# A change to a kernel

A Trainium2 kernel in Tile. Each change is traced through the code before it is run; then its result is given, and at the end why.

## The inputs

From the reference program:

~~~python
D_MODEL = 1024
BATCH = 1
SEQ = 256
DEPTH = 1
N_META = 16
DN_HEADS = 4
DN_HEAD_DIM = 128
DN_WIDTH = DN_HEADS * DN_HEAD_DIM
DN_CONV = 4
DN_CHUNK = 64
SB_HEADS = 8
SB_HEAD_DIM = 64
SB_WIDTH = SB_HEADS * SB_HEAD_DIM
SB_BLOCK = 128
N_BRANCH = 2
IN_COLS = 4 * DN_WIDTH + 2 * DN_HEADS + 3 * SB_WIDTH + N_BRANCH * D_MODEL
SPLIT_POINTS = [3 * DN_WIDTH, 4 * DN_WIDTH, 4 * DN_WIDTH + DN_HEADS, 4 * DN_WIDTH + 2 * DN_HEADS,
                4 * DN_WIDTH + 2 * DN_HEADS + 3 * SB_WIDTH]
COL_DN_V0 = 2 * DN_WIDTH
COL_SB_V0 = 4 * DN_WIDTH + 2 * DN_HEADS + 2 * SB_WIDTH
N_GROUPS = 4
EXPERTS_PER_GROUP = 8
TOP_K_IN_GROUP = 2
EXPERT_FF = 256
DEEPNORM_ALPHA = (2.0 * DEPTH) ** 0.25
DEEPNORM_BETA = (8.0 * DEPTH) ** -0.25
LN_EPS = 1e-5
RMS_EPS = 1e-6
DEPTH_2 = 2
N_MIXERS = 3
N_HEADS = 8
HEAD_DIM = D_MODEL // N_HEADS
ROT_DIM = HEAD_DIM // 4
ROPE_THETA = 500000.0
MOBA_BLOCK = 256
MOBA_TOPK = 3
Q_CHUNK = 16
POOL_WINDOWS = (2, 4, 8, 16)
CONV_WIDTH = 3
def setup_inputs(seed=0):
    out = dict(first_inputs(seed))
    for name, value in second_inputs(seed + 1).items():
        if name != "x":
            out[name + "_2"] = value
    return out
def setup_inputs(seed=0):
    import zlib
    import numpy as np
    out = dict(_drawn_inputs(seed))
    spreads = {}
    factors = {'b_gate': 8.0,
     'dn_norm_g': 7.009,
     'router_group_b': 8.0,
     'router_expert_b': 8.0,
     'norm_mix_2': 4.647,
     'norm_final_2': 22.976,
     'norm_mlp_2': 7.479,
     'pool_scale_2': 8.0}
    for name, (base, spread) in spreads.items():
        noise = np.random.default_rng([zlib.crc32(name.encode()), seed]).standard_normal(out[name].shape)
        drawn = base * np.exp(spread * noise) if base else spread * noise
        out[name] = __import__('jax').numpy.asarray(drawn.astype(out[name].dtype))
    for name, factor in factors.items():
        out[name] = (out[name] * factor).astype(out[name].dtype)
    return out
~~~

## The kernel

This version passes the check below. Parts that the changes do not touch are left out, as marked.

~~~python
from contextlib import ExitStack
import numpy as np
import concourse.bass as bass
import concourse.tile as tile
from concourse import mybir
from concourse.bass import ds
from concourse._compat import with_exitstack
F32 = mybir.dt.float32
F32R = mybir.dt.float32r
I32 = mybir.dt.int32
AF = mybir.ActivationFunctionType
OP = mybir.AluOpType
AX = mybir.AxisListType
PSUM = bass.MemoryType.PSUM
D = 1024
SEQ = 256
META = 16
T = META + SEQ
H = 4
# ... lines 20 to 30 stand in the diff
WINDOWS = (2, 4, 8, 16)
def _consts():
    p = np.arange(128)
    i = p[None, :]
    j = p[:, None]
    parts = {}
    parts["ident"] = np.eye(128)
    parts["ones"] = np.ones((128, 128))
    parts["strict"] = np.where(i > j, 1.0, 0.0)
    tri = np.where(i <= j, 0.0, NEG)
    parts["causal"] = np.concatenate([tri, np.zeros((128, 128)), tri], axis=1)
    parts["iota"] = np.broadcast_to(np.arange(32.0) - 1000.0, (128, 32))
    parts["iota8"] = np.broadcast_to(np.arange(8.0), (128, 8))
    parts["rev4"] = np.broadcast_to(4.0 - np.arange(4.0), (128, 4))
    parts["eid"] = np.broadcast_to(np.concatenate([np.arange(32) // 4, np.arange(32) % 4]).astype(float), (128, 64))
    fr = np.float32(500000.0) ** (-np.arange(0, 32, 2, dtype=np.float32) / np.float32(32.0))
    parts["freq"] = np.broadcast_to(fr[None].astype(np.float32), (128, 16))
    parts["nincl"] = np.where(i >= j, 0.0, NEG)
    for s in (1, 2, 4, 8, 16, 32, 64):
        same = (i // (2 * s)) == (j // (2 * s))
# ... lines 51 to 69 left out
    parts["hmask"] = (np.arange(4)[None, :] == j // 32).astype(float)
    off, o = {}, 0
    for n, a in parts.items():
        off[n] = (o, a.shape[1])
        o += a.shape[1]
    arr = np.concatenate([np.asarray(a, np.float32) for a in parts.values()], axis=1)
    return np.ascontiguousarray(arr), off
_CARR, _COFF = _consts()
_NPERM = _COFF["nincl"][0]
def _pool_matrix():
    t = np.arange(SEQ)
    m = np.zeros((128, 4, 272), np.float32)
    for g, w in enumerate(WINDOWS):
        cnt = np.minimum(t + 1, w).astype(np.float32)
        inside = (t[:, None] <= t[None, :]) & (t[:, None] > t[None, :] - w)
        f = np.where(inside, np.float32(1.0) / cnt[None, :], 0.0) - np.eye(SEQ)
# ... lines 86 to 98 left out
_VCOLS = {}
# ... lines 100 to 116 left out
def host_arrays(inp):
# ... lines 118 to 123 left out
    dnh = np.zeros((128, 2), np.float32)
# ... lines 125 to 135 left out
    a["pos"] = np.ascontiguousarray(f["positions_2"].reshape(2, 128).T)
# ... lines 137 to 158 left out
    ab = np.zeros((1024, 36), np.float32)
# ... lines 160 to 167 left out
    wexp = np.empty((8, 12, 128, 4, 512), np.float32)
    wexp[:, :8, :, :, :256] = gt.transpose(0, 2, 3, 1, 4)
    wexp[:, :8, :, :, 256:] = up.transpose(0, 2, 3, 1, 4)
    dn = f["expert_w_down"][0].reshape(8, 4, 2, 128, 2, 512)
    wexp[:, 8:] = dn.transpose(0, 4, 2, 3, 1, 5).reshape(8, 4, 128, 4, 512)
    a["wexp"] = wexp
# ... lines 174 to 179 left out
        return np.concatenate(o, axis=0)
    pw = f["pool_w_2"][0].reshape(4, 2, 128, 2, 128).transpose(2, 0, 3, 1, 4).reshape(1, 128, 2048)
    qkv = xst(f["attn_w_qkv_2"][0]).reshape(6, 2, 128, 2048)[[0, 2, 1, 3, 4, 5]].reshape(12, 128, 2048)
    a["poolm"] = _pool_matrix()
    post = [qkv, pair(wst(f["attn_w_o_2"][0]), 2), mlp(f["mlp_w_up_2"][0], f["mlp_w_down_2"][0]),
            pw, mlp(f["mlp_w_up_2"][1], f["mlp_w_down_2"][1])]
    a["wpost"] = np.ascontiguousarray(np.concatenate(post, axis=0))
    return a
@with_exitstack
def tile_hybrid_block(ctx: ExitStack, tc: tile.TileContext, A, out, dump=None, stop=99):
    nc = tc.nc
    V, S, G, PE = nc.vector, nc.scalar, nc.gpsimd, nc.tensor
    dump = dump or (lambda *a: None)
    perm = ctx.enter_context(tc.tile_pool(name="perm", bufs=1))
# ... lines 194 to 199 stand in the diff
    wsm = perm.tile([128, 576], F32, name="wsm")
    def C(n, p=slice(0, 128)):
        o, w = _COFF[n]
        return cst[p, o:o + w] if o < _NPERM else cpre[p, o - _NPERM:o - _NPERM + w]
    def col(n, i):
        o, _ = _VCOLS[n]
        return colv[:, o + i:o + i + 1]
    def row(n, pool, tag="row"):
        o, w = _ROWS[n]
        t = pool.tile([128, w], F32, tag=tag, name="row_" + n)
        src = A["rowv"]
        nc.sync.dma_start(t, bass.AP(tensor=src.tensor, offset=src.offset + o, ap=[[0, 128], [1, w]]))
        return t
# ... lines 213 to 216 left out
    def split_into(hi, lo, src, sub=None):
        S.copy(hi, src)
        (sub or V).tensor_tensor(lo, src, hi.bitcast(F32), op=OP.subtract)
    class Stream:
        def __init__(self, dram, n_chunks):
            self.dram, self.i, self.n, self.raw, self.q, self.got = dram, 0, n_chunks, [], [], 0
        def load(self, n):
            while self.got < min(n, self.n):
                self.raw.append(load_chunk(self.dram, self.got))
                self.got += 1
        def split(self):
            i, q = divmod(self.i, 2)
            self.i += 1
            if q == 0:
# ... lines 231 to 237 stand in the diff
        def ahead(self):
            while self.i < 2 * self.n and len(self.q) < 2:
                self.split()
        def half(self):
            self.ahead()
            return self.q.pop(0)
    def ws_half(stream, m0, nk, xh, xl, width, fn, newbank):
        wh, wl = stream.half()
        for q in range(8 // nk):
            p = newbank()
            for k in range(nk):
                o = (q * nk + k) * 128
                PE.matmul(p[:, :width], wh[:, o:o + 128], xh[:, k, :], start=k == 0, stop=False)
# ... lines 251 to 265 left out
    def rsqrt(x, shape):
# ... lines 267 to 270 left out
        ti = small.tile([128, n], I32, tag=f"rs_i{n}", name="rs_i")[:P]
        V.tensor_scalar(ti, x.bitcast(I32), 1, None, op0=OP.arith_shift_right)
        V.tensor_scalar(y.bitcast(I32), ti, -1.0, float(0x5F1FFFF9), op0=OP.mult, op1=OP.add)
        V.tensor_tensor(t, y, y, op=OP.mult)
        V.tensor_tensor(t, t, x, op=OP.mult)
        V.scalar_tensor_tensor(z, t, -RS_A, y, op0=OP.add, op1=OP.mult)
        V.tensor_tensor(t, z, z, op=OP.mult)
        V.tensor_tensor(t, t, x, op=OP.mult)
        V.tensor_scalar(y, t, RS_Q[0], RS_Q[1], op0=OP.mult, op1=OP.add)
        V.tensor_tensor(y, y, t, op=OP.mult)
        V.scalar_tensor_tensor(y, y, RS_Q[2], z, op0=OP.add, op1=OP.mult)
        return y
    def rsqrt1(x):
        P = x.shape[0]
        ti = small.tile([128, 1], I32, tag="r1_i", name="r1_i", bufs=4)[:P]
        y, z, t = [small.tile([128, 1], F32, tag=f"r1_{k}", name="r1", bufs=4)[:P] for k in "yzt"]
        V.tensor_scalar(ti, x.bitcast(I32), 1, None, op0=OP.arith_shift_right)
        V.tensor_scalar(y.bitcast(I32), ti, -1.0, float(0x5F1FFFF9), op0=OP.mult, op1=OP.add)
        V.scalar_tensor_tensor(t, y, x, y, op0=OP.mult, op1=OP.mult)
        V.scalar_tensor_tensor(z, t, -RS_A, y, op0=OP.add, op1=OP.mult)
        V.scalar_tensor_tensor(t, z, x, z, op0=OP.mult, op1=OP.mult)
        V.tensor_scalar(y, t, RS_Q[0], RS_Q[1], op0=OP.mult, op1=OP.add)
        V.tensor_tensor(y, y, t, op=OP.mult)
        V.scalar_tensor_tensor(y, y, RS_Q[2], z, op0=OP.add, op1=OP.mult)
# ... lines 295 to 307 left out
    px = ctx.enter_context(ExitStack())
    pre = px.enter_context(tc.tile_pool(name="pre", bufs=1))
    ps = ctx.enter_context(tc.tile_pool(name="ps", bufs=8, space=PSUM))
    mixx = px.enter_context(ExitStack())
    mix = mixx.enter_context(tc.tile_pool(name="mix", bufs=1, side="right"))
    def bank(name="bank"):
        return ps.tile([128, 512], F32, tag="bank", name=name)
    m_sb = pre.tile([16, D], F32, tag="odh", name="m_sb")
    nc.sync.dma_start(m_sb, A["meta"])
    for c in range(2):
        nc.sync.dma_start(h0[:, c, :], A["x"][c * 128:(c + 1) * 128, :])
    nc.sync.dma_start(colv, A["colv"])
    nc.sync.dma_start(cst, A["cst"][:, :_NPERM])
    wpre = Stream(A["wpre"], len(PRE_ORDER) // 2)
    wpre.load(1)
    nc.sync.dma_start(wsm, A["wsm"])
    wpre.load(2)
    cpre = pre.tile([128, _CARR.shape[1] - _NPERM], F32, name="cpre")
    nc.sync.dma_start(cpre, A["cst"][:, _NPERM:])
    wpre.load(3)
    gdn = row("dn_norm_g", pre, "gdn")
    eb = pre.tile([128, 2, D], F32, tag="g1", name="eb")
    for q in range(2):
        src = A["rowv"]
        nc.sync.dma_start(eb[:, q, :], bass.AP(tensor=src.tensor, offset=src.offset + q * D, ap=[[0, 128], [1, D]]))
    ident = C("ident")
    hh = pre.tile([128, 8, T], F32R, tag="hh", name="hh")
    hl = pre.tile([128, 8, T], F32R, tag="hl", name="hl")
    pk = [bank("pk") for _ in range(8)]
    for src, a, n in ((m_sb, 0, 16), (h0[:, 0, :], 16, 128), (h0[:, 1, :], 144, 128)):
        mu, r = ln_stats(src)
        V.tensor_scalar(src, src, mu, r, op0=OP.subtract, op1=OP.mult)
        for k in range(8):
            PE.transpose(pk[k][:, a:a + n], src[:, k * 128:(k + 1) * 128], ident[:n, :n])
# ... lines 342 to 351 left out
    for c in range(2):
        for q in range(2):
            G.tensor_tensor(h0[:, c, :], h0[:, c, :], eb[:, q, :], op=OP.add if q else OP.mult)
# ... lines 355 to 360 left out
    cv = lambda m: (cq, kT, cvv)[m // 4][:, m % 4, :]
    def dn_evac(m, p):
# ... lines 363 to 367 left out
        S.activation(cv(m), ac, AF.Tanh)
        V.scalar_tensor_tensor(cv(m), cv(m), 1.0, ac, op0=OP.add, op1=OP.mult)
# ... lines 370 to 392 left out
    def invert(At, n, levels, nm):
# ... lines 394 to 397 left out
        bc = lambda m: C(m)[:, None, :].to_broadcast([128, n, 128])
        t0 = mix.tile([128, W], F32, tag=f"inv_t{n}", name="inv_t", bufs=2)
        G.tensor_tensor(w3(t0), w3(At), bc("lev1"), op=OP.mult)
# ... lines 401 to 406 left out
        for s in levels:
            last = s == levels[-1]
            Bt = mix.tile([128, W], F32, tag=f"inv_t{n}", name="inv_b", bufs=2)
            G.tensor_tensor(w3(Bt), w3(At), bc(f"lev{s}"), op=OP.mult)
# ... lines 411 to 427 left out
    def delta():
# ... lines 429 to 450 left out
        for i, (a, b) in enumerate(CH):
            p = bank()
            prow.append(p)
            for h in range(4):
                PE.transpose(p[:b - a, HS[h]], kT[:, h, a:b], ident)
            for h in range(4):
                S.activation(junk(b - a), p[:b - a, HS[h]], AF.Square, accum_out=ssk[:b - a, i * 4 + h:i * 4 + h + 1])
# ... lines 458 to 460 left out
        for i, (a, b) in enumerate(CH):
# ... lines 462 to 480 left out
        G.memset(zz, 0.0)
        for q in (0, 32, 96):
            qs = slice(q, q + 4)
            V.tensor_tensor(zz[qs].rearrange("p (h c) -> p h c", c=32)[:, :, :16],
                            C("zmask")[qs].rearrange("p (h c) -> p h c", c=32)[:, :, :16],
                            st[qs, None, 0:16].to_broadcast([4, 4, 16]), op=OP.mult)
        pz = bank()
        PE.matmul(pz[:, 0:128], C("sel3")[:, 1:2].to_broadcast([128, 128]), zz, start=True, stop=True)
        PE.matmul(pz[:, 128:131], zz, C("sel3"), start=True, stop=True)
# ... lines 490 to 492 left out
        V.scalar_tensor_tensor(dm, pz[:, 0:128], mcol[:, 1:2], C("nincl_m"), op0=OP.subtract, op1=OP.add)
        S.activation(dm, dm, AF.Exp)
        V.tensor_tensor(dm, dm, C("strict_m"), op=OP.mult)
        yield
        mk = mix.tile([128, 128], F32, name="mk")
        G.memset(mk, 0.0)
        G.tensor_copy(mk.rearrange("p (h c) -> p h c", c=32)[:, :, :16], kT[:, :, :16])
        edl = mix.tile([128, 2, 4], F32, name="edl")
        di = {}
        for c in range(2):
# ... lines 503 to 509 left out
            for h in range(4):
                V.scalar_tensor_tensor(di[c][:, HS[h]], pd[:, HS[h]], pc[c][:, 32 + h:33 + h], C("nincl"),
# ... lines 512 to 520 left out
        for c in range(2):
            a = META + c * 128
            ds_ = mix.tile([128, 512], F32, tag="inv_u4", name="dstr", bufs=2)
            G.tensor_tensor(v3(ds_), v3(di[c]), C("strict")[:, None, :].to_broadcast([128, 4, 128]), op=OP.mult)
# ... lines 525 to 531 left out
            gens.append(invert(At, 4, (2, 4, 8, 16, 32, 64), f"{c}"))
# ... lines 533 to 542 left out
        for h in range(4):
            sq = mix.tile([128, T], F32, tag="cacc", name="sq", bufs=3)
            S.activation(sq, cq[:, h, :], AF.Square)
            for c in range(2):
                PE.matmul(pn[:, c * 4 + h:c * 4 + h + 1], sq[:, META + c * 128:META + c * 128 + 128],
                          C("ones")[:, 0:1], start=True, stop=True)
        V.tensor_scalar(rq, pn[:, :8], 1e-6, None, op0=OP.add)
        rq = rsqrt(rq, (128, 8))
        V.tensor_scalar(rq, rq, float(128.0 ** -0.5), None, op0=OP.mult)
        yield
        mv_ = mix.tile([128, 128], F32, name="mvt")
        G.memset(mv_, 0.0)
        G.tensor_copy(mv_.rearrange("p (h c) -> p h c", c=32)[:, :, :16], cvv[:, :, :16])
# ... lines 556 to 568 left out
        live = [0, 1, 2]
        while live:
# ... lines 571 to 581 left out
        V.tensor_tensor(v3(vb), vd[:, None, :].to_broadcast([128, 4, 128]),
                        C("hmask")[:, :, None].to_broadcast([128, 4, 128]), op=OP.mult)
# ... lines 584 to 590 left out
        for c in range(2):
# ... lines 592 to 627 left out
            for h in range(4):
                S.activation(junk(128), oraw[:, c, HS[h]], AF.Square, accum_out=ss[:, h:h + 1])
# ... lines 630 to 638 left out
        ofin.append(oraw)
    ofin = []
    def stick(j, sb):
        vrow = mix.tile([128, 3, 128], F32, tag="sbv", name="sbv", bufs=2)
        p = bank()
        for i, (a, b) in enumerate(CH):
# ... lines 645 to 654 left out
        for h in range(2):
            V.scalar_tensor_tensor(zs[:, h, :], zz_[h][:, :416], 0.125, C("sbmask"), op0=OP.mult, op1=OP.add)
        S.activation(e, zs, AF.Abs)
        S.activation(e, e, AF.Exp, scale=-1.0)
        S.activation(e, e, AF.Ln, bias=1.0)
        yield
        V.scalar_tensor_tensor(e, zs, 0.0, e, op0=OP.max, op1=OP.add)
# ... lines 662 to 665 left out
        G.tensor_tensor(zs, zs, e, op=OP.subtract)
# ... lines 667 to 672 left out
        for h in range(2):
            pt = bank()
            for i, a in enumerate((16, 160, 288)):
                PE.transpose(pt[:, HS[i]], zs[:, h, a:a + 128], ident)
            for i, a in enumerate((0, 144)):
# ... lines 678 to 690 left out
    def fill():
        sb = None
        pz2 = [None, None]
        for kind, m in FILL:
            if kind == "sb":
# ... lines 696 to 698 left out
                if m % 3 == 2:
                    sticks.append(stick(m // 3, sb))
            elif kind == "z":
# ... lines 702 to 704 left out
                if m == 3:
                    for c in range(2):
# ... lines 707 to 709 left out
                        G.tensor_tensor(v3(zr[:, c, :]), v3(zr[:, c, :]), gdn[:, None, :].to_broadcast([128, 4, 128]),
# ... lines 711 to 718 left out
    for n, m in enumerate(DN_ORDER):
# ... lines 720 to 722 left out
        if n in DN_STEPS:
            next(M)
    m_on = f_on = True
    while m_on or f_on or sticks:
# ... lines 727 to 730 left out
        if sticks and next(sticks[0], "end") == "end":
            sticks.pop(0)
    oraw = ofin[0]
    for c in range(2):
        V.tensor_tensor(oraw[:, c, :], oraw[:, c, :], zr[:, c, :], op=OP.mult)
        p = bank()
        for h in range(4):
            PE.transpose(p[:, HS[h]], oraw[:, c, HS[h]], ident)
        split_into(odh[:, :, c * 128:(c + 1) * 128], odl[:, :, c * 128:(c + 1) * 128], v3(p))
    mixx.close()
    rowp = ctx.enter_context(tc.tile_pool(name="rowp", bufs=2, side="right", reuse_waits="tile"))
    r2x = ctx.enter_context(ExitStack())
    ring2 = r2x.enter_context(tc.tile_pool(name="ring2", bufs=N_RING2, side="right", reuse_waits="tile"))
    exq = []
# ... lines 745 to 760 stand in the diff
    def sb_evac(m, p):
        V.scalar_tensor_tensor(gT(8 + m), gT(8 + m), 1.0, p[:, :SEQ], op0=OP.add, op1=OP.mult)
    def dn_merge(m, p):
        V.scalar_tensor_tensor(gT(m), gT(m), 1.0, p[:, :SEQ], op0=OP.add, op1=OP.mult)
        G.tensor_tensor(gT(m), gT(m), gT(8 + m), op=OP.add)
        S.activation(mh[:, m, :], gT(m), AF.Copy, scale=0.5)
        V.scalar_tensor_tensor(ml[:, m, :], gT(m), 0.5, mh[:, m, :].bitcast(F32), op0=OP.mult, op1=OP.subtract)
    wpre.ahead()
    for i in range(4):
        prefetch(i // 2)
        ws_half(wpre, 2 * i, 4, osh, osl, SEQ, sb_evac, bank)
    for i in range(4):
        prefetch(2 + i // 2)
        ws_half(wpre, 2 * i, 4, odh, odl, SEQ, dn_merge, bank)
    pw = {}
    for n in range(2):
        pw[n] = [bank(), bank()]
        for k0 in range(0, 8, 2):
            prefetch(4 + n * 4 + k0 // 2)
# ... lines 780 to 786 left out
    def accs():
        return [[bank("acc") for _ in range(2)] for _ in range(2)]
    evac_i = [0]
    def evac(dst, src):
        evac_i[0] += 1
        if evac_i[0] % 2:
            S.copy(dst, src)
        else:
            V.tensor_copy(dst, src)
    def transposed(src, newbank=bank2):
        ps4 = [newbank() for _ in range(4)]
        for c in range(2):
            for k in range(8):
                PE.transpose(ps4[k // 2][:, (k % 2) * 256 + c * 128:(k % 2) * 256 + c * 128 + 128],
                             src[:, c, k * 128:(k + 1) * 128], ident)
        return [ps4[k // 2][:, (k % 2) * 256:(k % 2 + 1) * 256] for k in range(8)]
    def normalise(src, before):
        for c in range(2):
            before(c)
            mu, r = ln_stats(src[:, c, :])
            if c == 0:
                V.tensor_scalar(src[:, c, :], src[:, c, :], mu, r, op0=OP.subtract, op1=OP.mult)
            else:
                nm = small.tile([128, 1], F32, tag="nm", name="nm")
                V.scalar_tensor_tensor(nm, mu, -1.0, r, op0=OP.mult, op1=OP.mult)
                S.activation(src[:, c, :], src[:, c, :], AF.Identity, bias=nm, scale=r)
    def affine(i, dst, src, g, b):
        if i % 2:
            V.tensor_scalar(dst, src, g, b, op0=OP.mult, op1=OP.add)
        else:
            S.activation(dst, src, AF.Identity, bias=b, scale=g)
    mx = ctx.enter_context(ExitStack())
    ring3[0] = mx.enter_context(tc.tile_pool(name="ring3", bufs=N_RING3, reuse_waits="tile"))
    moe = mx.enter_context(tc.tile_pool(name="moe", bufs=1, reuse_waits="tile"))
    rb = row("rb", moe, "rb")
# ... lines 822 to 828 left out
    lT = moe.tile([36, SEQ], F32, name="lT")
# ... lines 830 to 833 left out
    L = moe.tile([128, 2, 36], F32, name="L")
    V.tensor_tensor(L, pl2[:, :72].rearrange("p (c n) -> p c n", n=36),
                    rb[:, None, :].to_broadcast([128, 2, 36]), op=OP.add)
    def rt(shape, name, dt=F32, **kw):
        return moe.tile([128] + shape, dt, name=name, **kw)
    def tt(o, a, b, op):
        V.tensor_tensor(o, a, b, op=op)
    gm = rt([2, 1], "gm")
    V.tensor_reduce(gm, L[:, :, 0:4], axis=AX.X, op=OP.max)
    gd = rt([2, 4], "gd")
    tt(gd, L[:, :, 0:4], gm.to_broadcast([128, 2, 4]), OP.subtract)
    goh = rt([2, 4], "goh")
    V.scalar_tensor_tensor(goh, gd, -(2.0 ** -25), C("rev4")[:, None, :].to_broadcast([128, 2, 4]),
                           op0=OP.is_ge, op1=OP.mult)
    gm2 = rt([2, 1], "gm2")
    V.tensor_reduce(gm2, goh, axis=AX.X, op=OP.max)
    tt(goh, goh, gm2.to_broadcast([128, 2, 4]), OP.is_equal)
    g48 = goh[:, :, :, None].to_broadcast([128, 2, 4, 8])
    sl_ = rt([2, 4, 8], "sl")
    tt(sl_, L[:, :, 4:36].rearrange("p c (g e) -> p c g e", e=8), g48, OP.mult)
    sel = rt([2, 8], "sel")
    V.tensor_reduce(sel, sl_.rearrange("p c g e -> p c e g"), axis=AX.X, op=OP.add)
    top = rt([2, 8], "top")
    tix = rt([2, 8], "tix", mybir.dt.uint32)
# ... lines 858 to 861 left out
    tf = rt([2, 2, 1], "tf")
    V.tensor_copy(tf[:, :, :, 0], tix[:, :, 0:2])
    oh = rt([2, 2, 8], "oh")
    for c in range(2):
        tt(oh[:, c], C("iota8")[:, None, :].to_broadcast([128, 2, 8]), tf[:, c].to_broadcast([128, 2, 8]), OP.is_equal)
    m8 = rt([2, 8], "m8")
    tt(m8, oh[:, :, 0, :], oh[:, :, 1, :], OP.add)
    msk = rt([2, 4, 8], "msk")
# ... lines 870 to 872 left out
    PE.matmul(pr[:, 0:64], C("strict"), msk_, start=True, stop=False)
    PE.matmul(pr[:, 32:64], C("ones"), msk_[:, 0:32], start=False, stop=True)
    rk = rt([2, 32], "rk")
    V.scalar_tensor_tensor(rk.rearrange("p c e -> p (c e)"), msk_, -1000.0, pr[:, :64], op0=OP.mult, op1=OP.add)
    def one_hot(g):
        t = moe.tile([128, 2, 128], F32, tag="G", name="G", bufs=2)
        tt(t.rearrange("p c (e j) -> p c e j", j=CAP), C("iota")[:, None, None, :].to_broadcast([128, 2, 4, CAP]),
           rk[:, :, g * 4:(g + 1) * 4, None].to_broadcast([128, 2, 4, CAP]), OP.is_equal)
# ... lines 881 to 883 left out
    PE.matmul(pc_[:, 0:32], C("ones"), msk_[:, 0:32], start=True, stop=False)
    PE.matmul(pc_[:, 0:32], C("ones"), msk_[:, 32:64], start=False, stop=True)
    ge_ = rt([2, 4], "ge")
    S.activation(ge_, gd, AF.Exp)
    gs = rt([2, 1], "gs")
    V.tensor_reduce(gs, ge_, axis=AX.X, op=OP.add)
    w2 = rt([2, 2, 1], "w2")
    tt(w2[:, :, 1, :], top[:, :, 1:2], top[:, :, 0:1], OP.subtract)
    S.activation(w2[:, :, 1, :], w2[:, :, 1, :], AF.Exp)
    wd = rt([2, 1], "wd")
# ... lines 894 to 899 left out
    cmb = rt([2, 4, 8], "cmb")
    tt(cmb, m8[:, :, None, :].to_broadcast([128, 2, 4, 8]), g48, OP.mult)
    cmb_ = cmb.rearrange("p c g e -> p c (g e)")
    cnt = rt([32], "cnt")
    nb = rt([32], "nb")
    ci = rt([32], "ci")
    cx = rt([32], "cx")
    ctr = rt([1], "ctr")
    n_ext = moe.tile([1, 1], I32, name="n_ext")
    def count_blocks():
        V.tensor_copy(cnt, pc_[:, 0:32])
        V.tensor_scalar(nb, cnt, float(CAP), None, op0=OP.is_gt)
        for m_ in range(2, SEQ // CAP):
# ... lines 913 to 951 stand in the diff
        for k0 in range(0, 8, 4):
            p = bank2()
            for k in range(k0, k0 + 4):
                for c in range(2):
                    PE.matmul(p[:, (k - k0) * 128:(k - k0 + 1) * 128], h0[:, c, k * 128:(k + 1) * 128], Gt[:, c, :],
                              start=c == 0, stop=c == 1)
            for k in range(k0, k0 + 4):
                affine(k, xt[:, k, :], p[:, (k - k0) * 128:(k - k0 + 1) * 128], col("ln1g", k), col("ln1b", k))
        return xt
# ... lines 961 to 968 stand in the diff
        off = rt([32], "xoff")
        V.tensor_scalar(off, cx, ctr, float(CAP), op0=OP.subtract, op1=OP.mult)
        V.tensor_scalar(off, off, float(-CAP), None, op0=OP.add)
        jk = rt([32], "xjk")
        who = rt([2], "xwho")
        for q in range(2):
            V.scalar_tensor_tensor(jk, act, 1.0, C("eid")[:, q * 32:(q + 1) * 32], op0=OP.mult, op1=OP.mult,
                                   accum_out=who[:, q:q + 1])
        whoi = moe.tile([1, 2], I32, name="xwhoi")
# ... lines 978 to 992 stand in the diff
            V.scalar_tensor_tensor(jk, act, 1.0, cmb_[:, c, :], op0=OP.mult, op1=OP.mult, accum_out=s1[:, c, 1:2])
            V.tensor_scalar(gx[:, c, :], C("iota"), s1[:, c, 0:1], None, op0=OP.is_equal)
            V.tensor_scalar(gxc[:, c, :], gx[:, c, :], s1[:, c, 1:2], None, op0=OP.mult)
        px_ = bank2()
        for k in range(8):
# ... lines 998 to 1012 stand in the diff
                w = weights(k // 2)
            PE.matmul(pg[:CAP, :], xx[:, k, :], w[:, (k % 2) * 512:(k % 2 + 1) * 512], start=k == 0, stop=k == 7)
        hid = moe.tile([128, 256], F32, tag="hid", name="xhid", bufs=2)[:CAP]
        S.activation(hid, pg[:CAP, :256], AF.Silu)
        V.tensor_tensor(hid, hid, pg[:CAP, 256:], op=OP.mult)
        pt = bank2()
        for q in range(2):
            PE.transpose(pt[:, q * CAP:(q + 1) * CAP], hid[:, q * 128:(q + 1) * 128], ident[:CAP, :CAP])
        hT = rt([2, CAP], "xhT")
        S.copy(hT.rearrange("p q s -> p (q s)"), pt[:, :2 * CAP])
        for n in range(2):
            ys = moe.tile([128, 512], F32, tag="ys", name="xys", bufs=2)[:CAP]
            w = weights(4 + n)
            py = bank2()
            for q in range(2):
                PE.matmul(py[:CAP, :], hT[:, q, :], w[:, q * 512:(q + 1) * 512], start=q == 0, stop=q == 1)
            S.copy(ys, py[:CAP, :])
# ... lines 1030 to 1035 stand in the diff
        for c in range(2):
            for a in pend:
                scatter(*a, c)
        pend.clear()
# ... lines 1040 to 1049 stand in the diff
        tt(gc.rearrange("p c (e j) -> p c e j", j=CAP), Gt.rearrange("p c (e j) -> p c e j", j=CAP),
           cmb.rearrange("p c g e -> p c (g e)")[:, :, g * 4:(g + 1) * 4, None].to_broadcast([128, 2, 4, CAP]), OP.mult)
        if g + 1 < NG:
            Gt = one_hot(g + 1)
        pg = bank2()
        for k in range(8):
            w = exq.pop(0).rearrange("p (e n) -> p e n", n=512)
            for e in range(4):
                PE.matmul(pg[32 * e:32 * e + 32, :], xt[:, k, 32 * e:32 * e + 32], w[:, e, :], start=k == 0, stop=k == 7)
            prefetch(n_slots)
            if k == 2:
                pP = bank2()
                for c in range(2):
                    PE.transpose(pP[:, c * 128:(c + 1) * 128], gc[:, c, :], ident)
                Pm = moe.tile([128, SEQ], F32, tag="Pm", name="Pm", bufs=2)
                evac(Pm, pP[:, :SEQ])
            if k == 4:
                if ya is None:
                    ya = accs()
                flush()
        hid = moe.tile([128, 256], F32, tag="hid", name="hid", bufs=2)
# ... lines 1071 to 1077 left out
        hT = moe.tile([128, 2, 128], F32, tag="hT", name="hT", bufs=2)
        evac(hT, pt[:, :256].rearrange("p (q s) -> p q s", s=128))
        for n in range(2):
            py = bank2()
            for i in range(2):
                w = exq.pop(0).rearrange("p (e n) -> p e n", n=512)
                for e in range(4):
                    PE.matmul(py[32 * e:32 * e + 32, :], hT[:, i, 32 * e:32 * e + 32], w[:, e, :],
                              start=i == 0, stop=i == 1)
                prefetch(n_slots)
            ys = moe.tile([128, 512], F32, tag="ys", name="ys", bufs=2)
            evac(ys, py)
            pend.append((g, n, Pm, ys))
        if g == NG - 2:
            g1 = row("ln1_g", rowp)
            b1 = row("ln1_b", rowp)
            for c in range(2):
                for t, op in ((g1, OP.mult), (b1, OP.add)):
                    G.tensor_tensor(h0[:, c, :], h0[:, c, :], t, op=op)
    flush()
    def added(c):
        for n in range(2):
            sl = (slice(None), c, slice(n * 512, n * 512 + 512))
            V.scalar_tensor_tensor(h0[sl], h0[sl], ALPHA, ya[c][n], op0=OP.mult, op1=OP.add)
    normalise(h0, added)
# ... lines 1103 to 1108 stand in the diff
        V.scalar_tensor_tensor(xl[:, k, :], x[:, k, :], col(gname, k), xh[:, k, :].bitcast(F32),
                               op0=OP.mult, op1=OP.subtract)
    def parts():
        return (post.tile([128, 8, SEQ], F32R, tag="xh", name="xh"), post.tile([128, 8, SEQ], F32R, tag="xl", name="xl"))
    x = post.tile([128, 8, SEQ], F32, name="x")
    xh, xl = parts()
    pk = transposed(h0)
    for k in range(8):
        affine(k, x[:, k, :], pk[k], col("ln2g", k), col("ln2b", k))
        scaled(x, k, "nmix0", xh, xl)
# ... lines 1119 to 1137 stand in the diff
    atx = ctx.enter_context(ExitStack())
    at = atx.enter_context(tc.tile_pool(name="at", bufs=1, reuse_waits="tile"))
    qkT = [at.tile([128, 8, SEQ], F32, name=n) for n in ("qT", "kTT")]
    vv = at.tile([128, 2, D], F32, name="vv")
    oh_ = at.tile([128, 8, SEQ], F32R, name="oh")
    ol_ = at.tile([128, 8, SEQ], F32R, name="ol")
    SC = float(1.0 / np.sqrt(128.0))
    rs = [None, None]
    def rope_rows(n, pb):
        out_ = []
        for c in range(2):
            r = at.tile([128, 4, 128], F32, tag="qrow", name="qrow", bufs=4)
            S.activation(r.rearrange("p h d -> p (h d)"), pb[c], AF.Copy, scale=rs[c])
            sn = trig[:, 0, c, None, :].to_broadcast([128, 4, 16])
            cs = trig[:, 1, c, None, :].to_broadcast([128, 4, 16])
            t4 = at.tile([128, 4, 4, 16], F32, tag="rot", name="rot", bufs=2)
            x1, x2 = r[:, :, 0:16], r[:, :, 16:32]
            for i_, (u_, v_) in enumerate(((x1, cs), (x2, sn), (x2, cs), (x1, sn))):
# ... lines 1156 to 1158 left out
            out_.append(r)
# ... lines 1160 to 1168 left out
    def scores(h):
# ... lines 1170 to 1173 left out
        V.tensor_tensor(sc, p[:, :384], C("causal"), op=OP.add)
# ... lines 1175 to 1181 left out
        V.tensor_scalar(sc[:, 0:128], sc[:, 0:128], mx_[:, 2:3], None, op0=OP.mult)
        V.tensor_scalar(sc[:, 128:384], sc[:, 128:384], mx_[:, 3:4], None, op0=OP.mult)
        scs[h] = sc
    pts = {}
    def probs(h):
        p = bank4()
        for i_ in range(3):
            PE.transpose(p[:, HS[i_]], scs[h][:, HS[i_]], ident)
        pts[h] = at.tile([128, 384], F32, tag="pT", name="pT", bufs=3)
        evac(pts[h], p[:, :384])
    def values(h):
        hs_ = slice(h * 128, h * 128 + 128)
        po = bank4()
# ... lines 1195 to 1202 stand in the diff
        pb = [bank2(), bank2()]
        for k0 in range(0, 8, 2):
            xs_half(wpost, k0, 8, xh, xl, pb)
            if n == 0 and k0 == 4:
                rs[:] = rstd_columns(acc, bank4)
            if k0 == 2:
                for f in later:
                    f()
                later = []
            if n == 4 and k0 >= 4:
                scores(k0 // 2 - 2)
            if n == 5:
                scores(2 + k0 // 2)
                probs(k0 // 2)
        if n < 4:
            later.append(rope_rows(n, pb))
        else:
            for c in range(2):
                S.activation(vv[:, c, (n - 4) * 512:(n - 3) * 512], pb[c], AF.Copy, scale=rs[c])
    scores(6)
    values(0)
    scores(7)
    values(1)
    for h in range(4, 8):
        probs(h)
        values(h - 2)
    values(6)
    values(7)
    def residual(gname, xh, xl, acc):
# ... lines 1232 to 1241 stand in the diff
    atx.close()
    dump("x1", x)
    if stop <= 3:
        return
    def mlp(xh, xl, acc, after):
        ac = [bank4("acc") for _ in range(4)]
        hb, r2 = {}, []
        def up(g):
            hh_ = post.tile([128, 4, SEQ], F32R, tag="mh", name="mhh", bufs=2)
            hl_ = post.tile([128, 4, SEQ], F32R, tag="ml", name="mhl", bufs=2)
            hb[g] = (hh_, hl_)
            def fn(m, p):
                t = post.tile([128, SEQ], F32, tag="relu", name="relu", bufs=3)
                S.activation(t, p[:, :SEQ], AF.Relu)
                V.tensor_tensor(t, t, t, op=OP.mult)
                split_into(hh_[:, m, :], hl_[:, m, :], t)
            for m in range(4):
                ws_half(wpost, m, 8, xh, xl, SEQ, fn, bank2)
        def tile_of(m, g, k, wh, wl, first, last):
            hh_, hl_ = hb[g]
            ms = slice(m * 128, m * 128 + 128)
            o = ac[m // 2][:, (m % 2) * 256:(m % 2 + 1) * 256]
            PE.matmul(o, wh[:, ms], hh_[:, k, :], start=first, stop=False)
            PE.matmul(o, wl[:, ms], hh_[:, k, :], start=False, stop=False)
# ... lines 1266 to 1272 stand in the diff
            r2.append(t)
        up(0)
        for g in range(8):
            if g < 7:
                up(g + 1)
            if g == 0:
                scale()
            if g < 7:
                for k in range(4):
                    wh, wl = wpost.half()
                    for m in range(8):
                        tile_of(m, g, k, wh, wl, g == 0 and k == 0 and m % 2 == 0, False)
                continue
            for k in range(0, 4, 2):
                ws = [wpost.half(), wpost.half()]
                for m in range(8):
                    for j in range(2):
                        tile_of(m, g, k + j, *ws[j], False, k + j == 3 and m % 2 == 1)
                    if k == 2 and m % 2:
                        t = post.tile([128, 2, SEQ], F32, tag="scaled", name="scaled", bufs=2)
# ... lines 1293 to 1301 stand in the diff
        return
    plx = ctx.enter_context(ExitStack())
    pl_ = plx.enter_context(tc.tile_pool(name="pool", bufs=1, reuse_waits="tile"))
    pmat = pl_.tile([128, 4, 272], F32, name="pmat")
    nc.sync.dma_start(pmat.rearrange("p g t -> p (g t)"), A["poolm"])
    ph = pl_.tile([128, 8, SEQ], F32R, name="ph")
    plo = pl_.tile([128, 8, SEQ], F32R, name="plo")
    rows = pl_.tile([128, 2, D], F32, name="rows")
    pr4 = []
    for kq in range(2):
        for c in range(2):
            p = bank2()
            for k in range(4):
                PE.transpose(p[:, HS[k]], x[:, kq * 4 + k, c * 128:(c + 1) * 128], ident)
            pr4.append((kq, c, p))
    rs = rstd_columns(acc2, bank4)
# ... lines 1318 to 1321 left out
            V.tensor_scalar(rows[:, c, kq * 512:(kq + 1) * 512], p, rs[c], None, op0=OP.mult)
    for g in range(4):
        p = bank2()
        for k in range(2):
            ks = slice((2 * g + k) * 128, (2 * g + k + 1) * 128)
            o = p[:, k * 256:(k + 1) * 256]
            PE.matmul(o[:, 128:256], rows[:, 1, ks], pmat[:, g, 144:272], start=True, stop=False)
            PE.matmul(o[:, 128:144], rows[:, 0, ks], pmat[:, g, 128:144], start=False, stop=True)
            PE.matmul(o[:, 0:128], rows[:, 0, ks], pmat[:, g, 0:128], start=True, stop=True)
        for k in range(2):
            kk = 2 * g + k
            pk_ = p[:, k * 256:(k + 1) * 256]
            S.activation(ph[:, kk, :], pk_, AF.Copy, scale=col("nmix1", kk))
# ... lines 1335 to 1341 stand in the diff
            m = 4 * q + j
            p = bank4()
            for k in range(2):
                ws_ = slice((j * 2 + k) * 128, (j * 2 + k + 1) * 128)
                kk = m // 2 * 2 + k
                PE.matmul(p[:, :SEQ], wh[:, ws_], ph[:, kk, :], start=k == 0, stop=False)
                PE.matmul(p[:, :SEQ], wl[:, ws_], ph[:, kk, :], start=False, stop=False)
# ... lines 1349 to 1359 stand in the diff
        if m % 4 == 3:
            for c in range(2):
                p = bank2()
                for k in range(4):
                    PE.transpose(p[:, HS[k]], x[:, m - 3 + k, c * 128:(c + 1) * 128], ident)
                pend[c].append(p)
    mlp(xh, xl, acc, last)
    dump("x4", x)
    rs = rstd_columns(acc2, bank4)
    for c in range(2):
        o = post.tile([128, D], F32, tag="ofin", name="ofin", bufs=2)
        for n in range(2):
            ns = slice(n * 512, n * 512 + 512)
# ... lines 1373 to 1388 left out
~~~

## The check

Each version is built for the chip and then run in the instruction-level simulator with its race detector on. The run must end, and the outputs must be finite and agree with the reference within bounds. A version can fail by a data race, a semaphore race, a deadlock, NaN or inf, wrong values, a read of memory that it has not written, or a refusal by the build. The simulator fills memory that was never written with NaN and refuses most reads of bytes that still belong to an earlier tile. Tile gives a tile its slot at its first write; tiles of one tag take their slots in the order in which the code first writes them, while other ready work may be reordered; a deadlock over slots is found when the kernel is built. The race detector takes semaphore waits and drains, with what follows from them, as order. Queue order serves between TensorE's matmuls and transposes, except in the row-tile case below; on another engine it does not order a compute instruction's write after an earlier compute instruction's read, whatever the distance. It also counts as data races, when nothing orders them, two engines on one PSUM bank and 32-partition quadrant, reads included; two matmuls from different row tiles of one tiling mode into one bank and quadrant; and two Pool instructions in which different Q7 cores both read or both write the same 16 partitions, the cores being counted from each operand's start partition. A wait on an engine's compute instruction covers its earlier compute instructions. Most reads of SBUF or PSUM bytes last written under another tensor's name are refused, padding included.

## Change 1, to the kernel above

~~~diff
--- before.py
+++ after.py
@@ -20,11 +20,12 @@
 SBH = 8
 NG = 8
 CAP = 32
-LOOP_AT = 3
+SPARE_AT = 2
+LOOP_AT = 5
 N_RING = 3
 N_RING2 = 10
 N_RING3 = 4
-DN_STEPS = (2, 4, 5, 6, 7, 8, 9, 10)
+DN_STEPS = (2, 4, 7, 8, 9, 10, 11)
 ALPHA = float(np.float32(2.0 ** 0.25))
 NEG = -1e30
 BIG = 1e30
@@ -194,6 +195,7 @@
     small = ctx.enter_context(tc.tile_pool(name="small", bufs=2))
     ring = ctx.enter_context(tc.tile_pool(name="ring", bufs=N_RING))
     cvt = ctx.enter_context(tc.tile_pool(name="cvt", bufs=2))
+    cvp = [cvt]
     act1 = ctx.enter_context(tc.tile_pool(name="act1", bufs=1))
     cst = perm.tile([128, _NPERM], F32, name="cst")
     colv = perm.tile([128, _NV], F32, name="colv")
@@ -231,7 +233,7 @@
                 self.load(i + N_RING)
                 self.cur = self.raw.pop(0)
             s = slice(q * 1024, q * 1024 + 1024)
-            w = cvt.tile([128, 2048], F32R, tag="cv", name="wsplit")
+            w = cvp[self.i // 2 % len(cvp)].tile([128, 2048], F32R, tag="cv", name="wsplit")
             wh, wl = w[:, :1024], w[:, 1024:]
             split_into(wh, wl, self.cur[:, s])
             self.q.append((wh, wl))
@@ -745,16 +747,20 @@
     exn = [0]
     n_slots = N_RING2 + N_RING + 2 + N_RING3
     def prefetch(n):
-        while len(exq) < n and exn[0] < 96:
+        while len(exq) < n and exn[0] < 99:
             i = exn[0]
             exn[0] += 1
             j = i % n_slots
             pool, tag = ((ring2, "w") if j < N_RING2 else (ring, "w") if j < N_RING2 + N_RING else
                          (cvt, "cv") if j < N_RING2 + N_RING + 2 else (ring3[0], "w"))
             t = pool.tile([128, 2048], F32, tag=tag, name="wexp")
-            last_load[0] = nc.sync.dma_start(t, A["wexp"][i // 12, i % 12].rearrange("p e n -> p (e n)"))
+            if 0 <= i - 12 * SPARE_AT < 3:
+                last_load[0] = spare_load[0](t, i - 12 * SPARE_AT)
+            else:
+                g, k = divmod(i if i < 12 * SPARE_AT else i - 3, 12)
+                last_load[0] = nc.sync.dma_start(t, A["wexp"][g, k].rearrange("p e n -> p (e n)"))
             exq.append(t)
-    last_load = [None]
+    last_load, spare_load = [None], [None]
     ring3 = [None]
     mh = pre.tile([128, 8, SEQ], F32R, tag="hh", name="mh")
     ml = pre.tile([128, 8, SEQ], F32R, tag="hl", name="ml")
@@ -913,39 +919,8 @@
             V.scalar_tensor_tensor(nb, cnt, float(CAP * m_), nb, op0=OP.is_gt, op1=OP.add)
         V.tensor_tensor_scan(ci, nb, nb, 0.0, op0=OP.add, op1=OP.bypass)
         tt(cx, ci, nb, OP.subtract)
-        V.tensor_copy(n_ext, ci[0:1, 31:32])
+        V.tensor_scalar(n_ext, ci[0:1, 31:32], -1.0, 0.0, op0=OP.add, op1=OP.max)
         V.memset(ctr, 0.0)
-    pos_i = perm.tile([128, 2], I32, name="pos_i")
-    nc.sync.dma_start(pos_i, A["pos"])
-    pos = perm.tile([128, 2], F32, name="pos")
-    V.tensor_copy(pos, pos_i)
-    ang = perm.tile([128, 2, 2, 16], F32, name="ang")
-    for c in range(2):
-        V.tensor_scalar(ang[:, 0, c, :], C("freq"), pos[:, c:c + 1], None, op0=OP.mult)
-    TWO_PI = 2.0 * np.pi
-    parts_, rest = [], TWO_PI
-    for bits in (8, 8, 8):
-        e_ = np.floor(np.log2(rest))
-        q_ = np.floor(rest / 2.0 ** (e_ - bits + 1)) * 2.0 ** (e_ - bits + 1)
-        parts_.append(float(q_))
-        rest -= q_
-    parts_.append(float(np.float32(rest)))
-    a0 = ang[:, 0].rearrange("p c f -> p (c f)")
-    a1 = ang[:, 1].rearrange("p c f -> p (c f)")
-    ki = perm.tile([128, 32], I32, name="ki")
-    kf = perm.tile([128, 32], F32, name="kf")
-    V.tensor_scalar(ki, a0, float(1.0 / TWO_PI), None, op0=OP.mult)
-    V.tensor_copy(kf, ki)
-    for q_ in parts_:
-        V.scalar_tensor_tensor(a0, kf, -q_, a0, op0=OP.mult, op1=OP.add)
-    PI = float(np.nextafter(np.float32(np.pi), np.float32(0)))
-    V.tensor_scalar(a1, a0, float(np.pi / 2), None, op0=OP.add)
-    V.tensor_scalar(kf, a1, PI, -TWO_PI, op0=OP.is_gt, op1=OP.mult)
-    V.tensor_tensor(a1, a1, kf, op=OP.add)
-    angf = ang.rearrange("p a c f -> p (a c f)")
-    V.tensor_scalar(angf, angf, PI, -PI, op0=OP.min, op1=OP.max)
-    trig = perm.tile([128, 2, 2, 16], F32, name="trig")
-    S.activation(trig.rearrange("p a c f -> p (a c f)"), angf, AF.Sin)
     prefetch(n_slots)
     def gather(g, Gt):
         xt = moe.tile([128, 8, 128], F32, tag="xt", name="xt", bufs=2)
@@ -961,8 +936,39 @@
     xt = gather(0, G0)
     count_blocks()
     ya = None
+    pos_i = moe.tile([128, 2], I32, name="pos_i")
+    nc.sync.dma_start(pos_i, A["pos"])
+    pos = moe.tile([128, 2], F32, name="pos")
+    V.tensor_copy(pos, pos_i)
+    ang = moe.tile([128, 2, 2, 16], F32, name="ang")
+    for c in range(2):
+        V.tensor_scalar(ang[:, 0, c, :], C("freq"), pos[:, c:c + 1], None, op0=OP.mult)
+    TWO_PI = 2.0 * np.pi
+    parts_, rest = [], TWO_PI
+    for bits in (8, 8, 8):
+        e_ = np.floor(np.log2(rest))
+        q_ = np.floor(rest / 2.0 ** (e_ - bits + 1)) * 2.0 ** (e_ - bits + 1)
+        parts_.append(float(q_))
+        rest -= q_
+    parts_.append(float(np.float32(rest)))
+    a0 = ang[:, 0].rearrange("p c f -> p (c f)")
+    a1 = ang[:, 1].rearrange("p c f -> p (c f)")
+    ki = moe.tile([128, 32], I32, name="ki")
+    kf = moe.tile([128, 32], F32, name="kf")
+    V.tensor_scalar(ki, a0, float(1.0 / TWO_PI), None, op0=OP.mult)
+    V.tensor_copy(kf, ki)
+    for q_ in parts_:
+        V.scalar_tensor_tensor(a0, kf, -q_, a0, op0=OP.mult, op1=OP.add)
+    PI = float(np.nextafter(np.float32(np.pi), np.float32(0)))
+    V.tensor_scalar(a1, a0, float(np.pi / 2), None, op0=OP.add)
+    V.tensor_scalar(kf, a1, PI, -TWO_PI, op0=OP.is_gt, op1=OP.mult)
+    V.tensor_tensor(a1, a1, kf, op=OP.add)
+    angf = ang.rearrange("p a c f -> p (a c f)")
+    V.tensor_scalar(angf, angf, PI, -PI, op0=OP.min, op1=OP.max)
+    trig = perm.tile([128, 2, 2, 16], F32, name="trig")
+    S.activation(trig.rearrange("p a c f -> p (a c f)"), angf, AF.Sin)
     lg, lb = _VCOLS["ln1g"][0], _VCOLS["ln1b"][0]
-    def overflow():
+    def who_is_next():
         act = rt([32], "xact")
         V.tensor_scalar(act, cx, ctr, None, op0=OP.is_le)
         V.scalar_tensor_tensor(act, ci, ctr, act, op0=OP.is_gt, op1=OP.mult)
@@ -978,15 +984,16 @@
         V.tensor_copy(whoi, who[0:1, :])
         eg = nc.values_load(whoi[0:1, 0:1], engines=[mybir.EngineType.SP], min_val=0, max_val=7)
         ej = nc.values_load(whoi[0:1, 1:2], engines=[mybir.EngineType.SP], min_val=0, max_val=3)
-        def weights(i):
-            t = rowp.tile([128, 1024], F32, tag="row", name="wx")
-            src = A["wexp"][ds(eg, 1), 2 * i:2 * i + 2, :, ds(ej, 1), :]
-            nc.sync.dma_start(t.rearrange("p (k n) -> p k n", n=512), src.rearrange("a k p b n -> p (a k) (b n)"))
-            return t
+        return act, off, eg, ej
+    def spare_weights(t, eg, ej, i, n):
+        src = A["wexp"][ds(eg, 1), i:i + n, :, ds(ej, 1), :]
+        return nc.sync.dma_start(t.rearrange("p (k n) -> p k n", n=512), src.rearrange("a k p b n -> p (a k) (b n)"))
+    def spare_tokens(act, off):
         gx = rt([2, CAP], "xG")
         gxc = rt([2, CAP], "xGc")
         sv = rt([2, 32], "xsv")
         s1 = rt([2, 2], "xs1")
+        jk = rt([32], "xjk2")
         for c in range(2):
             tt(sv[:, c, :], rk[:, c, :], off, OP.add)
             V.scalar_tensor_tensor(jk, act, 1.0, sv[:, c, :], op0=OP.mult, op1=OP.mult, accum_out=s1[:, c, 0:1])
@@ -998,15 +1005,17 @@
             for c in range(2):
                 PE.matmul(px_[:, k * CAP:(k + 1) * CAP], h0[:, c, k * 128:(k + 1) * 128], gx[:, c, :],
                           start=c == 0, stop=c == 1)
-        xx = moe.tile([128, 8, CAP], F32, tag="hT", name="xx", bufs=2)
+        xx = rt([8, CAP], "xx")
         V.tensor_tensor(xx, px_[:, :8 * CAP].rearrange("p (k s) -> p k s", s=CAP),
                         colv[:, lg:lg + 8, None].to_broadcast([128, 8, CAP]), op=OP.mult)
         V.tensor_tensor(xx, xx, colv[:, lb:lb + 8, None].to_broadcast([128, 8, CAP]), op=OP.add)
         pp = bank2()
         for c in range(2):
             PE.transpose(pp[:CAP, c * 128:(c + 1) * 128], gxc[:, c, :], ident)
-        pm = moe.tile([128, SEQ], F32, tag="Pm", name="xpm", bufs=2)[:CAP]
+        pm = moe.tile([CAP, SEQ], F32, name="xpm")
         V.tensor_copy(pm, pp[:CAP, :SEQ])
+        return xx, pm
+    def spare_block(xx, pm, weights):
         pg = bank2()
         for k in range(8):
             if k % 2 == 0:
@@ -1030,6 +1039,16 @@
             for c in range(2):
                 PE.matmul(ya[c][n], pm[:, c * 128:(c + 1) * 128], ys, start=False, stop=False)
         V.tensor_scalar(ctr, ctr, 1.0, None, op0=OP.add)
+    def overflow():
+        act, off, eg, ej = who_is_next()
+        xx, pm = spare_tokens(act, off)
+        def weights(i):
+            t = rowp.tile([128, 1024], F32, tag="row", name="wx")
+            spare_weights(t, eg, ej, 2 * i, 2)
+            return t
+        spare_block(xx, pm, weights)
+    act, off, eg, ej = who_is_next()
+    spare_load[0] = lambda t, j: spare_weights(t, eg, ej, 4 * j, 4)
     def scatter(g, n, Pm, ys, c):
         PE.matmul(ya[c][n], Pm[:, c * 128:(c + 1) * 128], ys, start=g == 0, stop=g == NG - 1)
     def flush():
@@ -1040,10 +1059,16 @@
     pend = []
     Gt = G0
     for g in range(NG):
+        if g == SPARE_AT - 1:
+            spare = spare_tokens(act, off)
+        if g == SPARE_AT:
+            wsp = [exq.pop(0) for _ in range(3)]
+            spare_block(*spare, lambda i: wsp[i // 2][:, (i % 2) * 1024:(i % 2 + 1) * 1024])
+            prefetch(n_slots)
         if g == LOOP_AT:
             flush()
             with tc.issue_after(last_load[0].ins):
-                n_x = nc.values_load(n_ext[0:1, 0:1], min_val=0, max_val=15)
+                n_x = nc.values_load(n_ext[0:1, 0:1], min_val=0, max_val=14)
             with tc.For_i(0, n_x, 1):
                 overflow()
         gc = moe.tile([128, 2, 128], F32, tag="gc", name="gc")
@@ -1103,6 +1128,7 @@
     mx.close()
     r2x.close()
     post = ctx.enter_context(tc.tile_pool(name="post", bufs=1, reuse_waits="tile"))
+    cvp.append(ctx.enter_context(tc.tile_pool(name="cvt2", bufs=2, reuse_waits="tile")))
     wpost = Stream(A["wpost"], 81)
     def scaled(x, k, gname, xh, xl):
         S.activation(xh[:, k, :], x[:, k, :], AF.Copy, scale=col(gname, k))
@@ -1119,19 +1145,24 @@
     dump("h2", x)
     if stop <= 2:
         return
-    def mean_square(x, k, acc):
-        sq = post.tile([128, SEQ], F32, tag="sq", name="sq", bufs=2)
-        S.activation(sq, x[:, k, :], AF.Square)
-        if k == 0:
-            G.tensor_copy(acc, sq)
+    def mean_square(x, m, acc):
+        sq = post.tile([128, 2, SEQ], F32, tag="sq", name="sq", bufs=2)
+        S.activation(sq, x[:, m - 1:m + 1, :], AF.Square)
+        if not acc:
+            acc.append(sq)
+        elif m < 7:
+            t = post.tile([128, 2, SEQ], F32, tag="acc", name="acc", bufs=2)
+            G.tensor_tensor(t, acc[0], sq, op=OP.add)
+            acc[0] = t
         else:
-            G.tensor_tensor(acc, acc, sq, op=OP.add)
-    def sum_tile():
-        return post.tile([128, SEQ], F32, tag="acc", name="acc", bufs=2)
+            acc.append(sq)
     def rstd_columns(acc, newbank):
         p = newbank()
         for c in range(2):
-            PE.matmul(p[:, c:c + 1], acc[:, c * 128:(c + 1) * 128], C("ones")[:, 0:1], start=True, stop=True)
+            for i, a in enumerate(acc):
+                for j in range(2):
+                    PE.matmul(p[:, c:c + 1], a[:, j, c * 128:(c + 1) * 128], C("ones")[:, 0:1],
+                              start=i == j == 0, stop=i == j == 1)
         t = small.tile([128, 2], F32, tag="ms", name="ms")
         V.tensor_scalar(t, p[:, :2], 1.0 / D, 1e-6, op0=OP.mult, op1=OP.add)
         return [rsqrt1(t[:, c:c + 1]) for c in range(2)]
@@ -1195,8 +1226,8 @@
         PE.matmul(po[:, 0:256], vv[:, 0, hs_], pts[h][:, 0:256], start=True, stop=False)
         PE.matmul(po[:, 128:256], vv[:, 1, hs_], pts[h][:, 256:384], start=False, stop=True)
         split_into(oh_[:, h, :], ol_[:, h, :], po[:, :256])
-    acc = sum_tile()
-    for k in range(8):
+    acc = []
+    for k in range(1, 8, 2):
         mean_square(x, k, acc)
     later = []
     for n in range(6):
@@ -1232,10 +1263,11 @@
         def fn(m, p):
             V.tensor_tensor(x[:, m, :], x[:, m, :], p[:, :SEQ], op=OP.add)
             scaled(x, m, gname, xh, xl)
-            mean_square(x, m, acc)
+            if m % 2:
+                mean_square(x, m, acc)
         return fn
     xh, xl = parts()
-    acc = sum_tile()
+    acc = []
     fn = residual("nmlp0", xh, xl, acc)
     for i in range(8):
         ws_half(wpost, i, 8, oh_, ol_, SEQ, fn, bank2)
@@ -1266,7 +1298,9 @@
             PE.matmul(o, wh[:, ms], hl_[:, k, :], start=False, stop=last)
         def scale():
             p = bank2()
-            PE.matmul(p[:, :SEQ], C("ones"), acc, start=True, stop=True)
+            for i, a in enumerate(acc):
+                for j in range(2):
+                    PE.matmul(p[:, :SEQ], C("ones"), a[:, j, :], start=i == j == 0, stop=i == j == 1)
             t = post.tile([128, SEQ], F32, tag="r2", name="r2")
             V.tensor_scalar(t, p[:, :SEQ], 1.0 / D, 1e-6, op0=OP.mult, op1=OP.add)
             V.reciprocal(t, t)
@@ -1293,9 +1327,8 @@
                         V.tensor_tensor(t, ac[m // 2].rearrange("p (a t) -> p a t", a=2),
                                         r2[0][:, None, :].to_broadcast([128, 2, SEQ]), op=OP.mult)
                         V.tensor_tensor(x[:, m - 1:m + 1, :], x[:, m - 1:m + 1, :], t, op=OP.add)
-                        after(m - 1)
                         after(m)
-    acc2 = sum_tile()
+    acc2 = []
     mlp(xh, xl, acc, lambda m: mean_square(x, m, acc2))
     dump("x2", x)
     if stop <= 4:
@@ -1335,7 +1368,7 @@
             V.scalar_tensor_tensor(plo[:, kk, :], pk_, col("nmix1", kk), ph[:, kk, :].bitcast(F32),
                                    op0=OP.mult, op1=OP.subtract)
     xh, xl = parts()
-    acc = sum_tile()
+    acc = []
     for q in range(2):
         wh, wl = wpost.half()
         for j in range(4):
@@ -1349,11 +1382,12 @@
                 PE.matmul(p[:, :SEQ], wh[:, ws_], plo[:, kk, :], start=False, stop=k == 1)
             V.scalar_tensor_tensor(x[:, m, :], p[:, :SEQ], col("pscale", m), x[:, m, :], op0=OP.mult, op1=OP.add)
             scaled(x, m, "nmlp1", xh, xl)
-            mean_square(x, m, acc)
+            if m % 2:
+                mean_square(x, m, acc)
     plx.close()
     dump("x3", x)
     nf = row("norm_final", rowp)
-    acc2 = sum_tile()
+    acc2 = []
     pend = [[], []]
     def last(m):
         mean_square(x, m, acc2)
~~~

### Trace

1. The diff, hunk by hunk.
- Constants: `SPARE_AT = 2`, `LOOP_AT = 5`, `DN_STEPS` goes from eight entries to seven.
- `cvp = [cvt]`; `Stream.split` picks its "cv" pool from `cvp`; later `cvt2` is appended.
- `prefetch`: 99 loads instead of 96, with loads 24 to 26 sent through `spare_load[0]`.
- `n_ext` becomes max(ci-1, 0).
- Rotary angle code moves after `count_blocks()`, its temporaries into `moe`; `trig` stays in `perm`.
- `overflow` splits into `who_is_next`, `spare_weights`, `spare_tokens`, `spare_block`; `xx` and `xpm` get tags of their own.
- In the expert loop, `spare_tokens` runs at g=1, `spare_block` at g=2, and the dynamic loop at g=5 with max_val 14.
- `mean_square` works on pairs of columns; `acc` is a list of two tiles; `rstd_columns`, `scale` and the callers follow.

2. Does prefetch reach `spare_load[0]` while it is None? `n_slots` = 10+3+2+4 = 19, so the prefetch before `gather` reaches at most i=18. Load 24 needs six pops, and pops start in the g loop, after `spare_load[0] = lambda ...`. After 24 pops (g=0 and g=1, 12 each) the head of `exq` is load 24, so `wsp` receives 24, 25, 26. Load 27 maps to divmod(24,12) = (2,0), and load 98 to divmod(95,12) = (7,11). The indices close.

3. Do the spare weights have the right shape? `spare_weights(t, eg, ej, 4*j, 4)` reads four k rows of 512 columns, which fills 2048. `lambda i: wsp[i // 2][:, (i % 2)*1024:...]` gives two rows per i. i=0..3 covers gate/up rows 0 to 7, and i=4,5 covers rows 8 to 11. This matches the old `2*i:2*i+2`.

4. With no overflow, does the spare block harm the result? `act` is then all zero, so `eg` and `ej` are 0 and `s1` is 0. `C("iota")` runs from -1000 to -969, so `is_equal` with 0 gives zeros and `gxc` is zero. `pm` is zero, and the products add zero. `ctr` becomes 1 and `n_ext` is max(-1, 0) = 0. With three blocks, one runs at g=2 and the loop runs two. The counts agree.

5. Are the tiles of the first `who_is_next` kept? `act` and `off` have single slots and are read at g=1; the second call is inside the g=5 loop, so the slots are released by then. `xx` and `xpm` are written at g=1 and read at g=2, with no other user of their tags before g=5. `xpm` has 32 partitions, and the matmul contracts 32 rows of `ys`. This closes.

6. Is `ya` open when `spare_block` runs? `ya` is made at g=0, k=4. Its start writes are scatters with `start=g == 0`, issued by the flush at g=1, k=4. Before g=2 all four tiles have been started, and the spare matmul uses `start=False, stop=False`. The accumulation is sound in itself.

7. Which "ys" slots are free at g=2? The lines are `ys = moe.tile([128, 512], F32, tag="ys", name="ys", bufs=2)` in the g loop and `tag="ys", name="xys", bufs=2` in `spare_block`. They share two slots. By hand:
- End of g=0: two tiles, (0,0) and (0,1), are in `pend`.
- g=1, k=4: the flush scatters both, which frees both slots. End of g=1: (1,0) and (1,1) are written and put in `pend`, filling both slots.
- g=2 start: `if g == SPARE_AT:` pops `wsp` and calls `spare_block`. No `flush()` stands before it, unlike the `g == LOOP_AT` branch, which begins with `flush()`.
- `S.copy(ys, py[:CAP, :])` for n=0 is the first write of an xys tile and needs the slot of (1,0) or (1,1).

Each is freed only after its reader, `scatter`, which the code issues in the flush at g=2, k=4.

8. Can the scheduler move those scatters earlier, since they are ready work? Scatter (1,0) writes `ya[c][0]`, and (1,1) writes `ya[c][1]`, both at c=0 and c=1. In code order the spare block writes `PE.matmul(ya[c][n], pm[...], ys, start=False, stop=False)` on those same tiles first. Tile records write-after-write dependencies from the code's order, so scatter (1,0) follows the spare matmul into `ya[c][0]`. Scatter (1,1) likewise follows the spare matmul into `ya[c][1]`.

The chain for n=0: the spare matmul needs xys0; xys0 needs a slot; the slot of (1,0) needs scatter (1,0); that scatter needs the spare matmul on `ya[c][0]`. Taking the slot of (1,1) instead needs scatter (1,1), which needs the spare matmul with xys1. Tiles of one tag are first written in code order, so xys1 comes after xys0. Both routes close into a cycle.

9. Could one half of the release suffice? A slot is freed only when all accessors are done, so both c scatters are needed. Every printed line of `spare_block` is between `pg = bank2()` and the `ctr` increment, and none scatters `pend`. The cycle does not depend on data, since this peeled call is static code.

10. Remaining: the squares. m=1 gives sq1; m=3 gives t = sq1+sq3; m=5 gives t2 = t+sq5; m=7 appends sq7. `acc` is [t2, sq7]. The third sq takes the slot of sq1 after the add, and the fourth that of sq3. sq7 is read by `rstd_columns` or `scale` before the next series needs its slot. `start=i == j == 0` and `stop=i == j == 1` mark the first and last of four matmuls. `last` still meets m=3 and m=7. This closes.

11. `split` raises `self.i` first, so the pools run cvt, cvt2, cvt2, cvt; four slots serve a queue of two. `wpre` sees only `cvt`. The delta generator that `DN_STEPS` drives is partly left out, so nothing is concluded there.

12. Weighing: indices, spare weights, the zero case and the squares hold. The unflushed `pend` at g=2 holds both "ys" slots, while their readers are ordered behind the spare block's writes to `ya`. That cycle stands on every schedule, and the slot allocator should meet it during the build. The forecast is a deadlock.

Verdict before the run: it deadlocks (chance of passing: 5 in 100).

### Result

The version deadlocked.

~~~text
DeadlockException: Deadlock detected!
Tile xys_3560 (needed by I-3564, InstTensorCopy from kernel.py::1038) is waiting for a slot of tag 'ys' of pool 'moe' (bufs=2); all of that tag's slots are held by ys_3526, ys_3541.
Tile gc_3835 (needed by I-3836, InstTensorTensor from kernel.py::846) is waiting for a slot of tag 'gc' (without tag= or offset=, a tile's tag is its name) of pool 'moe' (bufs=1); all of that tag's slots are held by gc_3708.
Tile G_4110 (needed by I-4111, InstTensorTensor from kernel.py::846) is waiting for a slot of tag 'G' (without tag= or offset=, a tile's tag is its name) of pool 'moe' (bufs=2); all of that tag's slots are held by G_3710, G_3837.
Tile bank_3712 (needed by I-3713, InstMatmult from kernel.py::1083) is waiting for a slot of tag 'bank' (without tag= or offset=, a tile's tag is its name) of pool 'ps' (bufs=8); all of that tag's slots are held by acc_3289, acc_3290, acc_3291, acc_3292, bank_3561, bank_3568, bank_3678, bank_3693.
Tile wexp_3717 (needed by I-3718, InstDMACopy from kernel.py::761) is waiting for a slot of tag 'w' of pool 'ring2' (bufs=10); all of that tag's slots are held by wexp_3518, wexp_3524, wexp_3533, wexp_3539, wexp_3575, wexp_3577, wexp_3579, wexp_3590, wexp_3596, wexp_3704.
Tile wexp_3816 (needed by I-3817, InstDMACopy from kernel.py::761) is waiting for a slot of tag 'w' of pool 'ring' (bufs=3); all of that tag's slots are held by wexp_3602, wexp_3613, wexp_3619.
Tile wexp_3844 (needed by I-3845, InstDMACopy from kernel.py::761) is waiting for a slot of tag 'cv' of pool 'cvt' (bufs=2); all of that tag's slots are held by wexp_3629, wexp_3635.
Tile wexp_3856 (needed by I-3857, InstDMACopy from kernel.py::761) is waiting for a slot of tag 'w' of pool 'ring3' (bufs=4); all of that tag's slots are held by wexp_3641, wexp_3683, wexp_3689, wexp_3698.
If the tiles on a line above must be live at the same time, raise bufs= for their tag or give some of them another tag.
[cut]
~~~

## Trying a fix

Steps 7 and 8 found it: xys_3560 is the spare block's first "ys" tile, and ys_3526 and ys_3541 are the two tiles of g=1 still in `pend`. The added `g == SPARE_AT` branch must scatter them first, as the `g == LOOP_AT` branch does.

~~~diff
--- before.py
+++ after.py
@@ -1063,4 +1063,5 @@
             spare = spare_tokens(act, off)
         if g == SPARE_AT:
+            flush()
             wsp = [exq.pop(0) for _ in range(3)]
             spare_block(*spare, lambda i: wsp[i // 2][:, (i % 2) * 1024:(i % 2 + 1) * 1024])
~~~

The scatters of g=1 now precede the spare matmuls in code order and need only tiles already written, so both slots can be released. The flush at g=2, k=4 then finds `pend` empty, and each block is still scattered once. No space or bank is added. The gc, G, bank and wexp waits look like followers. Faults behind the deadlock, such as the moved generator steps, remain possible. Chance of passing: 77 in 100.

The patched version passed the check.

The pass confirms that one `flush()` before `spare_block` clears the deadlock; the waits on gc, G, bank and wexp went with it. The patch cures the fault for the check, though the patched version was not run on a chip. It moves the scatters of g=1, in code order, from k=4 of g=2 to before the spare block. A tag of its own for `xys`, at more space in `moe`, is another place to mend, untested.

## Why change 1 failed

A tile can never get a slot when the release of every slot of its tag waits, directly or through other work, for that tile's own first write. Here Tile's write order on `ya` and its first-write order within a tag supply these waits. Before change 1, `flush()` stood ahead of the loop with `overflow()`, so `pend` was empty whenever an `xys` tile was first written.

On a chip. The build stops while the instructions are being ordered, so no program exists and nothing reaches a chip.

The trace in hindsight. Steps 7 and 8 decided it, and they hold. The message confirms the slot part; the write order on `ya` is not named there but follows from the code, and the pass agrees with it. Step 11 left open the generator that `DN_STEPS` drives; the patched version keeps that tuple and passed, which settles it for this check. The same pass bears out the load indices and paired squares of steps 2 and 10. It bears out the spare weights of step 3 only if some expert has more than `CAP` tokens in the check's inputs, which nothing printed shows; otherwise `pm` is zero and the weights need only be finite. No second fault showed behind the deadlock.

To carry over. When a block that allocates from a shared tag is placed ahead of deferred readers, list which tiles still hold that tag's slots and whether their releasing instructions come after the block in code order and have to wait for it, for example through a tile that both write.
